# A change to a kernel

A Trainium2 kernel in raw Bass. Each change is traced through the code before it is run; then its result is given, and at the end why.

## The inputs

From the reference program:

~~~python
D_MODEL = 1024
BATCH = 1
SEQ = 256
DEPTH = 2
GRID_W = 64
CTX_LEN = 256
HEAD_DIM = 64
MIX_WIDTH = D_MODEL
RET_WIDTH = MIX_WIDTH // 4
SSD_WIDTH = MIX_WIDTH // 2
NA_WIDTH = MIX_WIDTH - RET_WIDTH - SSD_WIDTH
RET_HEADS = RET_WIDTH // HEAD_DIM
RET_DK = HEAD_DIM
SSD_HEADS = SSD_WIDTH // HEAD_DIM
SSD_HEADDIM = HEAD_DIM
SSD_GROUPS = 2
SSD_STATE = 64
SSD_CONV = 3
NA_HEADS = NA_WIDTH // HEAD_DIM
NA_WIN_ROWS = 8
NA_WIN_COLS = 16
NA_QBLOCK_COLS = 16
NA_KEY_COLS = NA_QBLOCK_COLS + NA_WIN_COLS
SCAN_CHUNK = 128
N_EXPERTS = 16
N_GROUPS = 4
EXPERTS_PER_GROUP = N_EXPERTS // N_GROUPS
TOP_K = 2
D_EXPERT = D_MODEL // 2
ROPE_BASE = 10000.0
EPS = 1e-6
IN_COLS = 4 * RET_WIDTH + 2 * SSD_WIDTH + 2 * SSD_GROUPS * SSD_STATE + 2 * SSD_HEADS + 3 * NA_WIDTH
SSD_XBC = SSD_WIDTH + 2 * SSD_GROUPS * SSD_STATE
SSD_XB = SSD_WIDTH + SSD_GROUPS * SSD_STATE
kernel_name = "hybrid_prefix_retention_ssd_natten_moe"
~~~

The reference program's inputs, by name, type and shape:

~~~text
x: float32 [1, 256, 1024]
c: float32 [1, 1024]
ctx: float32 [1, 256, 1024]
c_ctx: float32 [1024]
w_mod: float32 [2, 1024, 6144]
b_mod: float32 [2, 6144]
norm_mix: float32 [2, 1024]
norm_ffn: float32 [2, 1024]
w_in: float32 [2, 1024, 3088]
w_out: float32 [2, 1024, 1024]
ret_decay_f: float32 [2, 4]
ret_decay_b: float32 [2, 4]
ssd_conv_w: float32 [2, 3, 768]
ssd_conv_b: float32 [2, 768]
ssd_dt_bias_f: float32 [2, 8]
ssd_dt_bias_b: float32 [2, 8]
ssd_a_log_f: float32 [2, 8]
ssd_a_log_b: float32 [2, 8]
ssd_d: float32 [2, 8]
ssd_norm: float32 [2, 512]
na_q_norm: float32 [2, 64]
na_k_norm: float32 [2, 64]
na_rpb: float32 [2, 4, 15, 31]
router_w: float32 [1024, 16]
router_b: float32 [16]
w_gate: float32 [2, 16, 1024, 512]
w_up: float32 [2, 16, 1024, 512]
w_down: float32 [2, 16, 512, 1024]
~~~

## The kernel

This version passes the check below. Parts that the changes do not touch are left out, as marked.

~~~python
from contextlib import ExitStack
import math
import numpy as np
import concourse.bass as bass
from concourse import mybir
F32 = mybir.dt.float32
U32 = mybir.dt.uint32
I32 = mybir.dt.int32
ALU = mybir.AluOpType
ACT = mybir.ActivationFunctionType
AX = mybir.AxisListType
P = 128
D = 1024
KD = D // P
DEPTH = 2
GRID = 64
CTX = 256
SEQ = 256
TOK = CTX + SEQ
NT = TOK // P
# ... lines 21 to 24 left out
NE = 16
FE = 512
# ... lines 27 to 34 stand in the diff
N_MOD = 12
N_OUT = 2
SLOT = 4096
C_ID, C_LE, C_GT, C_GE, C_LT, C_ONE, C_DRET = (P * i for i in range(7))
# ... lines 39 to 75 left out
def trunk(nc, ins, out):
    x, ctx_in = ins["x"], ins["ctx"]
    es = ExitStack()
    with es:
        sems = {}
        def S(name):
            if name not in sems:
                sems[name] = es.enter_context(nc.semaphore(name))
            return sems[name]
        def per_layer(name, l):
            T = len(tiles(l))
            jobs = in_jobs(l)
            a, d = emptied(jobs, len(jobs))
            table = {
                "mod_pe": mod_units(l), "mod_row": mod_units(l), "in_pe": len(jobs), "in_act": a, "in_dve": d, "out_pe": N_OUT * T, "res_dve": N_OUT * T,
                "a_sq": NT, "a_hn": NT, "a_tr": KD, "a_evac": KD // 2, "a_evac_dve": KD // 2, "f_sq": T, "f_hn": T, "f_tr": KD, "f_evac": KD // 2, "f_evac_dve": KD // 2,
                "conv_dve": 6, "conv_act": 6, "x_tr": 5, "x_evac": 5, "ret_tr": NT, "ret_evac": NT, "rope": 2,
                "na_sq": NT, "na_ss": NT, "na_norm": NT, "naT_tr": NT, "naT_evac": NT,
# ... lines 94 to 100 stand in the diff
            table.update({"h_end0": T // 2, "h_end1": T // 2})
            table.update(dict.fromkeys(("mf_dve", "mb_pool", "diag_pe"), 2 * T))
            table.update(dict.fromkeys(("s_pe", "mx_dve", "p_act", "pt_pe", "pt_dve", "pv_pe"), NA_H * T))
            table.update({"turn_pe": KD, "turn_act": KD, "f_stored": 16, "chosen_dve": 1, "pos_pe": 1, "rounds_dve": 1, "order_dve": 1})
            table.update(dict.fromkeys(("mod_turned", "mod_evac", "modA", "a_ms", "a_rs", "f_ms", "f_rs", "pad_zero", "na_ms", "na_rs",
                                        "dt_abs", "dt_ln", "nA_act", "loga", "cum_pe", "ex_act", "row0_pe",
                                        "row1_pe", "rt_pe", "rt_act", "rt_tr", "acc_zero"), 1))
            return table[name]
        def upto(name, l, n):
            return n + sum(per_layer(name, m) for m in range(l))
        def sb(name, *shape):
            return es.enter_context(nc.sbuf_tensor(name, [P, *shape], F32))
        h = sb("h", NT, D)
        featT = sb("featT", KD, TOK)
        tokA = sb("tokA", NT, D)
# ... lines 116 to 120 left out
        mod = sb("mod", DEPTH, 48, 2)
# ... lines 122 to 147 left out
        qk = carve(NT, 512)
        XV = carve(NT, NH * HD)
        at = cursor[0]
        nqk = carve(NT, 512)
# ... lines 152 to 154 left out
        nav = carve(NT, 256)
        BCT = carve(2, TOK)
        Bt = carve(NT, P)
        retT = carve(4, TOK)
        naT = carve(4, TOK)
# ... lines 160 to 167 left out
        xpad = carve(6, 2, CTX + 2)
        y = carve(NH, HD)
# ... lines 170 to 175 stand in the diff
        Mret = carve(RET_H, P)
        sU = carve(2, P)
# ... lines 178 to 183 left out
        diag = carve(2, D)
        grow = carve(2, D)
# ... lines 186 to 198 left out
        EX = carve(288)
# ... lines 200 to 242 left out
        ps = es.enter_context(nc.psum_tensor("ps", [P, 8, 512], F32))
        ident = const[:, C_ID:C_ID + P]
# ... lines 245 to 257 left out
        def heads(ap, n):
            return ap.rearrange("p (a b) -> p a b", a=n)
# ... lines 260 to 267 left out
        def triangle_rows(dst, a, m, tri):
            return (dst.rearrange("p (g h) c -> p g h c", g=2), spread2(a, P),
# ... lines 270 to 274 left out
        def tiles(l):
            return list(range(NT)) if l < DEPTH - 1 else [2, 3]
        def in_jobs(l):
# ... lines 278 to 287 stand in the diff
            return a, upto - a
# ... lines 289 to 295 stand in the diff
            return [d for d in (0, 1) if (d, t) not in ((0, 0), (1, 1))]
        def att_units(l):
# ... lines 298 to 300 left out
        def dve_jobs_done(l, name, i):
            jobs = in_jobs(l)
            n = next(n for n, q in enumerate(jobs) if q[0] == name and q[2] == i and q[3] == "D")
            return emptied(jobs, n + 1)[1]
        N_FIRST = 4
        STREAMS = [[(0, n) for n in range(N_FIRST)]]
        for l in range(DEPTH):
            STREAMS.append([(l, n) for n in range(N_FIRST, N_MOD)]
                           + [(l + 1, n) for n in range(N_FIRST) if l + 1 < DEPTH])
        def mod_width(l):
            return 512 if l == 0 else 256
        def mod_units(l):
            return len(STREAMS[l]) * 512 // mod_width(l)
        def mod_row(l, u):
            return ps[:, 6 + u % 2, :] if l == 0 else ps[:, 5, 0:256]
# ... lines 316 to 329 stand in the diff
                at = ns + per_point * (3 * n + point)
                return range(at, at + per_point)
            left = mod_units(l) - first_att
            return range(first_att + left * n // na, first_att + left * (n + 1) // na)
        def static_pieces():
            p = []
# ... lines 336 to 342 stand in the diff
        def slot_of(piece):
            g = static_pieces().index(piece)
            return (2, 3, 4, 1)[g] if g < len(STREAMS[0]) else g % 2
        def stream_of(piece):
            return next(n for n, q in enumerate(STREAMS) if piece[1:] in q)
        def landed(piece):
            ps_ = static_pieces()
            return 16 * sum(slot_of(q) == slot_of(piece) for q in ps_[:ps_.index(piece) + 1])
        def use_of(piece):
            kind, l, n = piece
            if kind == "mod":
                st = stream_of(piece)
                return "mod_pe", st, (STREAMS[st].index((l, n)) + 1) * 512 // mod_width(st)
            if kind == "in":
                return "in_pe", l, 1 + max(i for i, j in enumerate(in_jobs(l)) if j[0] == IN_PIECES[n][0])
# ... lines 358 to 395 left out
        def _(sp):
            sp.dma_start(const[:, :], ins["consts"]).then_inc(S("ld_const"), 16)
            sp.dma_start(condT[:, :, :], ins["condT"]).then_inc(S("ld_cond"), 16)
            def load_tokens():
                sp.dma_start(h[:, 0:2, :], ctx_in.rearrange("(t p) d -> p t d", p=P)).then_inc(S("ld_h0"), 16)
                sp.dma_start(h[:, 2:4, :], x.rearrange("(t p) d -> p t d", p=P)).then_inc(S("ld_h1"), 16)
            def load_rest():
                sp.dma_start(rw[:, :, :], ins["router_w"].rearrange("(k p) e -> p k e", p=P)).then_inc(S("ld_rw"), 16)
                rbt = ins["router_b"]
                sp.dma_start(rb[:, :], bass.AP(rbt.tensor, 0, [[0, P], [1, NE]])).then_inc(S("ld_rb"), 16)
                for l in range(DEPTH):
                    sp.dma_start(colp[:, l, :], ins["colp"][l]).then_inc(S("ld_colp"), 16)
            def load_static(piece):
# ... lines 409 to 412 left out
                sp.dma_start(slots[k][:, 0:KD * w], src).then_inc(S(f"piece{k}"), 16)
            def layer_rows(l):
                rp = ins["rowp"]
                sp.dma_start(rowp, bass.AP(rp.tensor, l * N_ROWP, [[0, P], [1, N_ROWP]])).then_inc(S("ld_rowp"), 16)
                sp.dma_start(bias.rearrange("p a b c -> p (a b c)"), ins["bias"][l]).then_inc(S("ld_bias"), 16)
            for l in range(DEPTH):
                nt = len(tiles(l))
                mine = [q for q in static_pieces() if l == (max(stream_of(q) - 1, 0) if q[0] == "mod" else q[1])]
                if l > 0:
                    sp.wait_ge(S("up_pe"), (first + R) * NE)
                for m, piece in enumerate(mine):
                    if l > 0 and m == 2:
                        for w in ("h_end0", "h_end1"):
                            sp.wait_ge(S(w), upto(w, l - 1, len(tiles(l - 1)) // 2))
                        layer_rows(l)
                    if before(piece) is not None and not (l > 0 and m < 2):
# ... lines 429 to 434 stand in the diff
                        load_rest()
                        layer_rows(l)
                def load_expert(e, c, j):
                    slot = 3 * c + j
                    src = (ins["w_gate"], ins["w_up"], ins["w_down"])[j]
                    w = src[l, e] if isinstance(e, int) else src[l, bass.ds(e, 1)].rearrange("o p c -> (o p) c")
                    sp.dma_start(slots[slot], w).then_inc(S(f"slot{slot}"), 16)
                sp.wait_ge(S("na_out"), upto("na_out", l, nt))
# ... lines 443 to 445 left out
                for n in range(N_OUT):
                    name, ll, value = use_of(("out", l, n))
                    sp.wait_ge(S(name), upto(name, ll, value))
                load_expert(0, 0, 0)
                load_expert(0, 0, 1)
                sp.wait_ge(S("zero_pool"), 1)
# ... lines 452 to 454 left out
                sp.wait_ge(S("order_dve"), upto("order_dve", l, 1))
                with sp.Fori(1, R * (NE // 2)) as i:
                    for c in range(2):
                        e = sp.value_load(order_i[0:1, bass.ds((i % (NE // 2)) * 2 + c, 1)], min_val=0, max_val=NE - 1)
                        for j, name in enumerate(("gate_pe", "up_pe", "dn_pe")):
                            sp.wait_ge(S(name), first * NE + i * 2 + (c - 1))
                            load_expert(e, c, j)
            sp.wait_ge(S("no_row"), 16 * DEPTH)
            for t in range(2):
                w = ("h_end0", "h_end1")[t]
                sp.wait_ge(S(w), upto(w, DEPTH - 1, 1))
                sp.dma_start(out[P * t:P * t + P, :], h[:, 2 + t, :]).then_inc(S("stored"), 16)
            sp.wait_ge(S("stored"), 32)
        @block.tensor
        def _(pe):
            mm = nc.tensor.matmul
            tr = nc.tensor.transpose
            pe.wait_ge(S("ld_const"), 16)
            def piece(q, w=512):
# ... lines 474 to 481 left out
            def mod_unit(l, u):
                n, c = divmod(u * mod_width(l), 512)
                q = ("mod", *STREAMS[l][n])
                if c == 0:
                    pe.wait_ge(S(f"piece{slot_of(q)}"), landed(q))
# ... lines 487 to 518 left out
            def project(l):
                jobs = in_jobs(l)
                pe.wait_ge(S("a_evac"), upto("a_evac", l, KD // 2))
                pe.wait_ge(S("a_evac_dve"), upto("a_evac_dve", l, KD // 2))
                for n, (name, kind, i, _) in enumerate(jobs):
# ... lines 524 to 526 left out
                    if n == 0 or jobs[n - 1][0] != name:
                        pe.wait_ge(S(f"piece{slot_of(('in', l, p))}"), landed(("in", l, p)))
                    if n >= 4:
                        a, d = emptied(jobs, n - 3)
                        pe.wait_ge(S("in_act"), upto("in_act", l, a))
# ... lines 532 to 534 left out
                    if kind == "f":
                        c = P * (i % 4)
                        lo = 0 if (l < DEPTH - 1 or i != 5) else CTX
                        for k in range(KD):
                            o = mm(bank[:, lo:TOK], W[:, k, c:c + P], featT[:, k, lo:TOK],
                                   start=k == 0, stop=k == KD - 1)
                    elif kind == "dt":
                        for t in range(NT):
                            for k in range(KD):
                                o = mm(bank[:, 16 * t:16 * t + 16], featT[:, k, P * t:P * t + P], W[:, k, 256:272],
                                       start=k == 0, stop=k == KD - 1)
                    else:
                        lo, hi = cols_needed(l, name, i)
                        for k in range(KD):
                            o = mm(bank[:, lo:hi], featT[:, k, P * i:P * i + P], W[:, k, lo:hi],
                                   start=k == 0, stop=k == KD - 1)
# ... lines 551 to 558 stand in the diff
                    pe.wait_ge(S("conv_act"), upto("conv_act", l, {4: 1, 5: 2}.get(f, f + 3)))
                    if n >= 2:
                        pe.wait_ge(S("x_evac"), upto("x_evac", l, n - 1))
                    src = BCT[:, 0, :] if f == 4 else xT[:, f, :]
                    for t in range(NT):
                        i = tr(ps[:, 4 + n % 2, P * t:P * t + P], src[:, P * t:P * t + P], ident)
                    i.then_inc(S("x_tr"), 1)
                for t in range(NT):
                    full = t in tiles(l)
                    if t >= 2:
                        pe.wait_ge(S("rope"), upto("rope", l, t - 1))
                        pe.wait_ge(S("ret_evac"), upto("ret_evac", l, t - 1))
                    for b in range(0 if full else 2, 4):
                        i = tr(ps[:, 6 + t % 2, P * b:P * b + P], qk[:, t, P * b:P * b + P], ident)
                    i.then_inc(S("ret_tr"), 1)
# ... lines 574 to 586 stand in the diff
                f, b = Aall[:, 0:NT * 2:2, :], Aall[:, 1:NT * 2:2, :]
                pe.wait_ge(S("x_evac"), upto("x_evac", l, 5))
                for n, (tri, a) in enumerate(((LE, f), (GE, b), (GT, f), (LT, b))):
                    mm(ps[:, 4, 48 * n:48 * n + 48], tri, a, start=True, stop=True)
                mm(ps[:, 4, 192:288], ONE, Aall[:, :, :], start=True, stop=True).then_inc(S("cum_pe"), 1)
            def states(l):
                pe.wait_ge(S("x_evac"), upto("x_evac", l, 5))
                pe.wait_ge(S("ret_evac"), upto("ret_evac", l, NT))
                for n, (d, t) in enumerate(STATE_STEPS):
# ... lines 596 to 599 left out
                    for g in range(2):
                        mm(bank[64 * g:64 * g + 64, 0:256], Bt[:, t, 64 * g:64 * g + 64],
# ... lines 602 to 606 left out
                    i.then_inc(S("st_pe"), 1)
                    for u in mod_at(l + 1, "state", n):
                        mod_unit(l + 1, u)
            def scan_tile(l, n, t):
# ... lines 611 to 616 left out
                for hf in range(2):
                    mm(ps[:, 6 + hf, :], GT, rf[:, 4 * hf:4 * hf + 4, :], start=True, stop=False)
                    i = mm(ps[:, 6 + hf, :], LT, rbk[:, 4 * hf:4 * hf + 4, :], start=False, stop=True)
# ... lines 620 to 624 left out
                for g in range(2):
                    s = slice(64 * g, 64 * g + 64)
                    mm(ps[:, 6 + g, 0:P], BCT[s, 0, c], BCT[s, 1, c], start=True, stop=True)
                for r in range(RET_H):
                    s = slice(64 * (r % 2), 64 * (r % 2) + 64)
                    o = P * (1 + r // 2)
                    i = mm(ps[:, 6 + r % 2, o:o + P], retT[s, 2 + r // 2, c], retT[s, r // 2, c],
                           start=True, stop=True)
                i.then_inc(S("sc_pe"), 1)
# ... lines 634 to 640 stand in the diff
                        s = slice(64 * g, 64 * g + 64)
                        for place in (0, 2):
                            mm(scan_out(1 + d, g, place, 2), BCT[s, 1, c], Hs[s, d, t, HD * place:HD * (place + 2)],
                               start=True, stop=True)
                    for r in range(RET_H):
                        s = slice(64 * (r % 2), 64 * (r % 2) + 64)
                        mm(scan_out(1 + d, r % 2, 4 + r // 2), retT[s, r // 2, c],
# ... lines 648 to 651 left out
                for g in range(2):
                    pe.wait_ge(S("mf_dve"), upto("mf_dve", l, 2 * n + g + 1))
                    pe.wait_ge(S("mb_pool"), upto("mb_pool", l, 2 * n + g + 1))
                    for j in range(4):
                        hd = 4 * g + j
                        o = scan_out(0, g, j)
                        mm(o, Mf[:, g, j, :], Vf[:, hd, :], start=True, stop=False)
                        i = mm(o, Mb[:, g, j, :], Vb[:, hd, :], start=False, stop=True)
                    i.then_inc(S("diag_pe"), 1)
                pe.wait_ge(S("mret_dve"), upto("mret_dve", l, n + 1))
                for r in range(RET_H):
                    g, o = r // 2, 256 + 64 * (r % 2)
                    i = mm(scan_out(0, g, 4 + r % 2), Mret[:, r, :], XV[:, t, 384 * g + o:384 * g + o + 64],
# ... lines 665 to 667 left out
                    mod_unit(l + 1, u)
            def scan(l):
# ... lines 670 to 680 stand in the diff
                def scores(n):
                    t, hd = un[n]
# ... lines 683 to 687 left out
                    i = mm(ps[:, n % 2, 0:keys], naT[s, hd // 2, P * t:P * t + P], naT[s, 2 + hd // 2, 0:keys],
                           start=True, stop=not lat)
                    if lat:
                        j = 2 - 2 * (t - 2)
                        pe.wait_ge(S("ld_bias"), upto("ld_bias", l, 16))
                        i = mm(ps[:, n % 2, CTX:TOK], ident, bias[:, hd, j:j + 4, :], start=False, stop=True)
                    i.then_inc(S("s_pe"), 1)
                def turn(n):
# ... lines 696 to 700 left out
                    for b in range(nk):
                        i = tr(ps[:, 2 + n % 2, P * b:P * b + P], Pm[:, n % 2, P * b:P * b + P], ident)
                    i.then_inc(S("pt_pe"), 1)
                def values(n):
                    t, hd = un[n]
# ... lines 706 to 711 stand in the diff
                        i = mm(ps[:, 4 + 2 * (tile % 2), 64 * hd:64 * hd + 64], PT[:, n % 2, b, :],
                               nav[:, b, 64 * hd:64 * hd + 64], start=b == 0, stop=b == nk - 1)
# ... lines 714 to 726 left out
            def output(l):
# ... lines 728 to 739 left out
                for half in range(N_OUT):
                    p = ("out", l, half)
                    pe.wait_ge(S(f"piece{slot_of(p)}"), landed(p))
# ... lines 743 to 785 left out
            def places(l):
# ... lines 787 to 789 left out
                mm(ps[:, 2, 0:n], ONE, chosen[:, 0:4 * len(tiles(l)), :], start=True, stop=True).then_inc(S("pos_pe"), 1)
# ... lines 791 to 871 left out
                    down(r, NE - 1)
            modulation(0)
# ... lines 874 to 881 stand in the diff
                norm_transpose(l, "f", tiles(l))
                router(l)
# ... lines 884 to 887 left out
        def _(act):
            A = nc.scalar.activation
            chain = [0]
            def link(ins):
                chain[0] += 1
                ins.then_inc(S("act_chain"), 1)
# ... lines 894 to 896 left out
            A(silT[:, :, 0:2], condT[:, :, :], ACT.Silu).then_inc(S("sil"), 1)
            def mod_rows(l, units):
                for u in units:
                    act.wait_ge(S("mod_pe"), upto("mod_pe", l, u + 1))
                    A(mod_copy(l, u), mod_row(l, u), ACT.Identity).then_inc(S("mod_row"), 1)
            def square_rows(l, which, ts):
                for t in ts:
# ... lines 904 to 908 left out
                    A(tokA[:, t, :], h[:, t, :], ACT.Square, accum_out=stat[:, t:t + 1]).then_inc(S(which + "_sq"), 1)
            def norm_evac(l, which, ts):
                m = 0 if which == "a" else 1
                act.wait_ge(S("modA"), upto("modA", l + m, 1))
                for k in range(0, KD, 2):
                    act.wait_ge(S(which + "_tr"), upto(which + "_tr", l, k + 1))
                    for seg in (segs(l) if which == 'f' else [0, 1]):
                        c = slice(CTX * seg, CTX * seg + CTX)
                        i = A(featT[:, k, c], ps[:, 1 + k % 4, c], ACT.Identity,
                              scale=modA[:, l, m, k, seg:seg + 1], bias=mod[:, l, 24 * m + k, seg:seg + 1])
                    i.then_inc(S(which + "_evac"), 1)
            def project(l):
                jobs = in_jobs(l)
                act.wait_ge(S("pad_zero"), upto("pad_zero", l, 1))
# ... lines 923 to 928 stand in the diff
                        if l < DEPTH - 1 or i != 5:
                            A(xpad[:, i, :, 1:CTX + 1], heads(bank, 2), ACT.Identity).then_inc(S("in_act"), 1)
                        else:
                            A(xpad[:, i, 1, 1:CTX + 1], bank[:, CTX:TOK], ACT.Identity).then_inc(S("in_act"), 1)
                    elif name == "ret_vg":
                        o = A(ret(XV[:, i, :], HD).rearrange("p g (j c) -> p j g c", j=2),
                              bank[:, 0:256].rearrange("p (j g c) -> p j g c", j=2, g=2), ACT.Identity)
                        if i in tiles(l):
                            o = A(tokA[:, i, 0:256], bank[:, 256:512], ACT.Silu)
# ... lines 938 to 943 stand in the diff
                    if f == 5 and l == DEPTH - 1:
                        dst = dst[:, CTX:TOK]
                    A(dst, dst, ACT.Silu).then_inc(S("conv_act"), 1)
            def na_norm(l):
                for t in range(NT):
                    lo = 0 if t in tiles(l) else 256
                    act.wait_ge(S("in_dve"), upto("in_dve", l, dve_jobs_done(l, "na_qk", t)))
                    if t > 0:
                        act.wait_ge(S("na_ss"), upto("na_ss", l, t))
                    A(sq[:, lo:512], nqk[:, t, lo:512], ACT.Square).then_inc(S("na_sq"), 1)
            def turn_scan_operands(l):
                for n, f in enumerate((4, 0, 1, 2, 3)):
                    act.wait_ge(S("x_tr"), upto("x_tr", l, n + 1))
                    src = heads(ps[:, 4 + n % 2, :], NT)
                    c = P * f + P * (f // 2)
                    dst = Bt[:, :, :] if f == 4 else XV[:, :, c:c + P]
                    A(dst, src, ACT.Identity).then_inc(S("x_evac"), 1)
                for t in range(NT):
                    lo = 0 if t in tiles(l) else 2
                    act.wait_ge(S("ret_tr"), upto("ret_tr", l, t + 1))
                    A(retT[:, lo:4, P * t:P * t + P], heads(ps[:, 6 + t % 2, :], 4)[:, lo:4, :],
                      ACT.Identity).then_inc(S("ret_evac"), 1)
            def turn_na_operands(l):
# ... lines 967 to 973 stand in the diff
                A(nA[:, :, :], heads(rowp[:, R_DEC:R_DEC + 24], 2), ACT.Exp).then_inc(S("nA_act"), 1)
                act.wait_ge(S("dt_abs"), upto("dt_abs", l, 1))
# ... lines 976 to 984 stand in the diff
                    mod_rows(l + 1, mod_at(l + 1, "state", n))
                def decays(n):
# ... lines 987 to 990 left out
                    A(E[:, :, :], heads(flat(6, 1024), SSD_H), ACT.Exp).then_inc(S("e_act"), 1)
# ... lines 992 to 995 left out
                for n in range(len(ts)):
# ... lines 997 to 1000 left out
                    A(heads(sq, 2), ssd(line(y2), HD), ACT.Square,
                      accum_out=stat[:, 8 + n:9 + n]).then_inc(S("yss_act"), 1)
# ... lines 1003 to 1008 stand in the diff
                    act.wait_ge(S("mx_dve"), upto("mx_dve", l, n + 1))
                    if n >= 2:
                        act.wait_ge(S("pt_pe"), upto("pt_pe", l, n - 1))
                    A(Pm[:, n % 2, 0:keys], ps[:, n % 2, 0:keys], ACT.Exp, bias=nmx[:, n:n + 1],
                      accum_out=nsum[:, n:n + 1]).then_inc(S("p_act"), 1)
                    mod_rows(l + 1, mod_at(l + 1, "unit", n))
            def mixT(l):
                ts = tiles(l)
                lo, hi = P * ts[0], P * ts[-1] + P
                for k in range(KD):
                    act.wait_ge(S("mix_tr"), upto("mix_tr", l, k + 1))
                    A(featT[:, k, lo:hi], ps[:, 6 + k % 2, lo:hi], ACT.Identity).then_inc(S("mixT"), 1)
            def gate_rows(l, which):
                act.wait_ge(S(f"row{which}_pe"), upto(f"row{which}_pe", l, 1))
                for seg in segs(l):
                    A(grow[:, seg, :], flat(2 * seg, 1024), ACT.Identity).then_inc(S(f"row{which}"), 1)
            def affinities(l):
                ts = tiles(l)
                act.wait_ge(S("rt_pe"), upto("rt_pe", l, 1))
                A(affT[:, P * ts[0]:TOK], ps[0:NE, 0, P * ts[0]:TOK], ACT.Sigmoid).then_inc(S("rt_act"), 1)
            def turn_back(l):
                ts = tiles(l)
                act.wait_ge(S("f_tr"), upto("f_tr", l, KD))
                for k in range(KD):
                    act.wait_ge(S("turn_pe"), upto("turn_pe", l, k + 1))
                    A(tokA[:, ts[0]:NT, P * k:P * k + P], heads(ps[:, 4 + k % 4, :], NT)[:, ts[0]:NT, :],
                      ACT.Identity).then_inc(S("turn_act"), 1)
# ... lines 1036 to 1038 left out
            def experts(l):
# ... lines 1040 to 1044 left out
                def turned_x(r, u):
# ... lines 1046 to 1048 left out
                    A(XT[:, u % 2, :, :], heads(flat(5, 1024), KD), ACT.Identity).then_inc(S("xT_act"), 1)
                def silu(r, q):
# ... lines 1051 to 1054 left out
                    A(hs[:, 0:n], ps[:, 0, 0:n], ACT.Silu).then_inc(S("hs_act"), 1)
                def turned_h(r, q):
# ... lines 1057 to 1060 left out
                    A(hT[:, 0:n, :], heads(ps[:, 2, 0:P * n], n), ACT.Identity).then_inc(S("hT_act"), 1)
# ... lines 1062 to 1085 left out
            for l in range(DEPTH):
# ... lines 1087 to 1089 left out
                square_rows(l, "a", range(NT))
                if l == 0:
# ... lines 1092 to 1101 stand in the diff
                square_rows(l, "f", tiles(l))
                gate_rows(l, 1)
# ... lines 1104 to 1108 left out
        def _(dve):
            V = nc.vector
            chain = [0]
            def link(ins):
                chain[0] += 1
                ins.then_inc(S("dve_chain"), 1)
                dve.wait_ge(S("dve_chain"), chain[0])
            def after(ins, name, l, n):
                ins.then_inc(S(name), 1)
# ... lines 1118 to 1148 left out
            def norm_evac(l, which):
                m = 0 if which == "a" else 1
                dve.wait_ge(S("modA"), upto("modA", l + m, 1))
                for k in range(1, KD, 2):
                    dve.wait_ge(S(which + "_tr"), upto(which + "_tr", l, k + 1))
                    for seg in (segs(l) if which == "f" else [0, 1]):
                        c = slice(CTX * seg, CTX * seg + CTX)
                        i = V.tensor_scalar(featT[:, k, c], ps[:, 1 + k % 4, c], modA[:, l, m, k, seg:seg + 1],
                                            mod[:, l, 24 * m + k, seg:seg + 1], ALU.mult, ALU.add)
                    i.then_inc(S(which + "_evac_dve"), 1)
            def project(l):
                jobs = in_jobs(l)
                for n, (name, kind, i, eng) in enumerate(jobs):
                    if eng != "D":
# ... lines 1163 to 1165 left out
                    if kind == "dt":
                        dve.wait_ge(S("ld_rowp"), upto("ld_rowp", l, 16))
                        V.tensor_tensor(dtr.rearrange("p (t d) h -> p t (d h)", t=NT), heads(bank[:, 0:64], NT),
                                        repeat(rowp[:, R_DTB:R_DTB + 16], NT), ALU.add).then_inc(S("in_dve"), 1)
                        dve.wait_ge(S("in_dve"), upto("in_dve", l, 1))
                        V.scalar_tensor_tensor(dta[:, :, :], dtr[:, :, :], -1.0, dtr[:, :, :], ALU.mult, ALU.max
                                               ).then_inc(S("dt_abs"), 1)
# ... lines 1173 to 1179 stand in the diff
                        ret_triangle(l)
                        na_squares(l)
                        chunk_weights(l)
            def convolve(l):
                for n, f in enumerate((4, 5, 0, 1, 2, 3)):
                    dve.wait_ge(S("in_act"), upto("in_act", l, n + 1))
                    full = l < DEPTH - 1 or f != 5
                    dst = heads(xT[:, f, :] if f < 4 else BCT[:, f - 4, :], 2)
                    sg = slice(0, 2) if full else slice(1, 2)
                    w = [colp[:, l, L_CW + 3 * f + j:L_CW + 3 * f + j + 1] for j in range(3)]
                    src = [xpad[:, f, sg, j:j + CTX] for j in range(3)]
                    link(V.tensor_scalar(dst[:, sg, :], src[0], w[0], colp[:, l, L_CB + f:L_CB + f + 1],
                                         ALU.mult, ALU.add))
                    link(V.scalar_tensor_tensor(dst[:, sg, :], src[1], w[1], dst[:, sg, :], ALU.mult, ALU.add))
                    V.scalar_tensor_tensor(dst[:, sg, :], src[2], w[2], dst[:, sg, :], ALU.mult, ALU.add
                                           ).then_inc(S("conv_dve"), 1)
            def na_squares(l):
                ts = tiles(l)
                for t in range(NT):
                    lo = 0 if t in ts else 4
# ... lines 1200 to 1206 left out
            def na_scale(l):
                dve.wait_ge(S("na_rs"), upto("na_rs", l, 1))
                for t in range(NT):
                    lo = 0 if t in tiles(l) else 4
                    v = heads(nqk[:, t, :], 8)[:, lo:8, :]
                    link(V.tensor_tensor(v, v, spread(rs[:, t, lo:8], HD), ALU.mult))
                    V.tensor_tensor(v, v, heads(rowp[:, R_NQK:R_NQK + 512], 8)[:, lo:8, :], ALU.mult
                                    ).then_inc(S("na_norm"), 1)
# ... lines 1215 to 1237 left out
            def chunk_weights(l):
                dve.wait_ge(S("ex_act"), upto("ex_act", l, 1))
# ... lines 1240 to 1248 left out
            def states(l):
                def weigh(n):
                    d, t = STATE_STEPS[n]
                    if n > 0:
                        dve.wait_ge(S("st_pe"), upto("st_pe", l, n))
# ... lines 1254 to 1256 left out
                for n, (d, t) in enumerate(STATE_STEPS):
                    if n + 1 < len(STATE_STEPS):
                        weigh(n + 1)
                    else:
                        dve.wait_ge(S("st_pe"), upto("st_pe", l, n + 1))
# ... lines 1262 to 1306 left out
            def scan_tail(l, n):
# ... lines 1308 to 1311 left out
                V.tensor_tensor(y2s, ys, heads(tokA[:, t, 256:768], 2), ALU.mult).then_inc(S("yz_dve"), 1)
# ... lines 1313 to 1371 left out
            def gate_diag(l, which):
                for seg in segs(l):
                    c = 24 * which + 16
                    V.tensor_tensor(heads(diag[:, seg, :], KD), repeat(ident, KD),
                                    spread(mod[:, l, c:c + 8, seg], P), ALU.mult).then_inc(S(f"diag{which}"), 1)
# ... lines 1377 to 1470 left out
            def experts(l):
# ... lines 1472 to 1512 left out
                def rows_of_round(r):
                    STEPS = 18
                    counted = [0]
                    def step(ins):
                        counted[0] += 1
                        ins.then_inc(S("row_steps"), 1)
# ... lines 1519 to 1543 left out
                def add_rows(n_round, lo, hi):
                    for q in range(lo, hi):
# ... lines 1546 to 1549 left out
                        V.scalar_tensor_tensor(tokA[:, t0 + t, :], back[q % 4], gate2[:, n, t0 + t:t0 + t + 1],
                                               tokA[:, t0 + t, :], ALU.mult, ALU.add).then_inc(S("acc_dve"), 1)
# ... lines 1552 to 1575 left out
                for n, t in enumerate(ts):
                    V.tensor_tensor(tokA[:, t, :], tokA[:, t, :], grow[:, t // 2, :], ALU.mult
                                    ).then_inc(S("ffn_dve"), 1)
                    if n % 2 == 1:
                        dve.wait_ge(S("ffn_dve"), upto("ffn_dve", l, n + 1))
                        V.tensor_tensor(h[:, t, :], h[:, t, :], tokA[:, t, :], ALU.add).then_inc(S("h_end1"), 1)
# ... lines 1582 to 1600 left out
        def _(pool):
            G = nc.gpsimd
            chain = [0]
            def link(ins):
                chain[0] += 1
                ins.then_inc(S("pool_chain"), 1)
# ... lines 1607 to 1609 left out
            def rope(l):
                for n, t in enumerate((2, 3)):
                    pool.wait_ge(S("in_dve"), upto("in_dve", l, dve_jobs_done(l, "ret_qk", t)))
# ... lines 1613 to 1652 left out
            def scan_tail(l, n):
# ... lines 1654 to 1656 left out
                G.tensor_tensor(dx.rearrange("p (g h) c -> p g h c", g=2),
                                ssd(XV[:, t, :], HD).rearrange("p g (h c) -> p g h c", h=4),
                                spread2(heads(rowp[:, R_D:R_D + SSD_H], 2), HD), ALU.mult).then_inc(S("dx_pool"), 1)
# ... lines 1660 to 1702 left out
            for l in range(DEPTH):
# ... lines 1704 to 1720 left out
                pool.wait_ge(S("ld_rowp"), upto("ld_rowp", l, 16))
# ... lines 1722 to 1743 left out
def _layout(i):
# ... lines 1745 to 1751 left out
    w_in = np.asarray(i["w_in"])
# ... lines 1753 to 1773 left out
def kernel(**inputs):
# ... lines 1775 to 1778 left out
    ins = {k[3:]: nc.dram_tensor(k, v.shape, mybir.dt.from_np(v.dtype), kind="ExternalInput").ap()
# ... lines 1780 to 1784 left out
~~~

## The check

Each version is built for the chip and then run in the instruction-level simulator with its race detector on. The run must end, and the outputs must be finite and agree with the reference within bounds. A version can fail by a data race, a semaphore race, a deadlock, NaN or inf, wrong values, a read of memory that it has not written, or a refusal by the build. The simulator fills memory that was never written with NaN and refuses most reads of bytes that still belong to an earlier tile. The race detector takes semaphore waits and drains, with what follows from them, as order. Queue order serves between TensorE's matmuls and transposes, except in the row-tile case below; on another engine it does not order a compute instruction's write after an earlier compute instruction's read, whatever the distance. It also counts as data races, when nothing orders them, two engines on one PSUM bank and 32-partition quadrant, reads included; two matmuls from different row tiles of one tiling mode into one bank and quadrant; and two Pool instructions in which different Q7 cores both read or both write the same 16 partitions, the cores being counted from each operand's start partition. A wait on an engine's compute instruction covers its earlier compute instructions. Most reads of SBUF or PSUM bytes last written under another tensor's name are refused, padding included.

## Change 1, to the kernel above

~~~diff
--- before.py
+++ after.py
@@ -27,8 +27,9 @@
 EPS = 1e-6
 SCALE = HD ** -0.5
 NEG = -1e30
-IN_PIECES = (("bc_dt", 2048, 272), ("x", 1536, 512), ("ret_qk", 0, 512), ("ret_vg", 512, 512),
-             ("z", 1024, 512), ("na_qk", 2320, 512), ("na_v", 2832, 256))
+IN_PIECES = (("bc_dt", 2048, 272), ("x", 1536, 512), ("ret_qk", 0, 512), ("na_qk", 2320, 512),
+             ("ret_vg", 512, 512), ("z", 1024, 512), ("na_v", 2832, 256))
+N_IN = len(IN_PIECES) - 1
 BIG = 8
 SMALL_CAP = P // 2
 NO_ROW = BIG * P + (NE - BIG) * SMALL_CAP
@@ -94,7 +95,7 @@
                 "rf_dve": T + 1, "rb_pool": T + 1, "seg_pe": T + 1, "e_act": T + 1,
                 "vw_dve": 6, "st_pe": 6, "h_dve": 6, "mix_tr": KD, "mixT": KD,
                 "diag0": len(segs(l)), "row0": len(segs(l)), "diag1": len(segs(l)), "row1": len(segs(l)),
-                "ld_rowp": 16, "ld_bias": 16,
+                "ld_rowp": 16, "ld_bias": 16, "ld_nvw": 16, "nv_pe": NT, "nv_act": NT // 2,
             }
             table.update(dict.fromkeys(("sc_pe", "sl_dve", "mret_dve", "v_pool", "y_pe", "comb_dve", "dx_pool", "yz_dve",
                                         "yss_act", "gn_ms", "gn_rs", "na_out", "ffn_dve"), T))
@@ -170,6 +171,7 @@
         y2 = carve(NH, HD)
         Pm = carve(2, 512)
         sq = Pm[:, 0, :]
+        nvw = qk.rearrange("p t c -> p (t c)").rearrange("p (k c) -> p k c", k=KD)
         at_gate = cursor[0]
         E = carve(SSD_H, P)
         Eret = carve(RET_H, P)
@@ -278,10 +280,9 @@
             jobs = [("bc_dt", "f", 4, "A"), ("bc_dt", "f", 5, "A"), ("bc_dt", "dt", 0, "D")]
             jobs += [("x", "f", f, "A") for f in range(4)]
             jobs += [("ret_qk", "t", t, "D") for t in range(NT)]
+            jobs += [("na_qk", "t", t, "D") for t in range(NT)]
             jobs += [("ret_vg", "t", t, "A") for t in range(NT)]
             jobs += [("z", "t", t, "A") for t in tiles(l)]
-            jobs += [("na_qk", "t", t, "D") for t in range(NT)]
-            jobs += [("na_v", "t", t, "D") for t in range(NT)]
             return jobs
         def emptied(jobs, upto):
             a = sum(j[3] == "A" for j in jobs[:upto])
@@ -289,7 +290,7 @@
         def cols_needed(l, piece, t):
             full = l < DEPTH - 1 or t >= 2
             return {"ret_qk": (0 if full else 256, 512), "ret_vg": (0, 512 if full else 256),
-                    "z": (0, 512), "na_qk": (0 if full else 256, 512), "na_v": (0, 256)}[piece]
+                    "z": (0, 512), "na_qk": (0 if full else 256, 512)}[piece]
         STATE_STEPS = ((0, 0), (1, 1), (0, 1), (1, 0), (0, 2), (1, 3))
         STATE_NEXT = {(0, 0): 1, (0, 1): 2, (0, 2): 3, (1, 1): 0, (1, 0): 3, (1, 3): 2}
         def dirs_of(t):
@@ -316,14 +317,18 @@
         def mod_lag(l):
             return 2 if l == 0 else 1
         def mod_copy(l, u):
+            if l > 0 and u < mods_in_scan(l):
+                return tokA[:, u % 4, 768:768 + mod_width(l)]
             at = 512 * (u % 4)
             return featT.rearrange("p k c -> p (k c)")[:, at:at + mod_width(l)]
         def mod_columns(l):
             return ps[:, 5, 384:480]
+        def mods_in_scan(l):
+            return len(STATE_STEPS) - 2 + 3 * len(tiles(l - 1))
         def mod_at(l, step, n, point=0):
             ns, na = len(STATE_STEPS) - 2, len(att_units(l - 1))
             per_point = 1
-            first_att = ns + per_point * 3 * len(tiles(l - 1))
+            first_att = mods_in_scan(l)
             if step == "state":
                 return range(n - 2, n - 1) if n >= 2 else range(0)
             if step == "tile":
@@ -336,7 +341,7 @@
             for l in range(DEPTH):
                 if l == 0:
                     p += [("mod", *q) for q in STREAMS[0]]
-                p += [("in", l, n) for n in range(len(IN_PIECES))]
+                p += [("in", l, n) for n in range(N_IN)]
                 p += [("mod", *q) for q in STREAMS[l + 1]]
                 p += [("out", l, n) for n in range(N_OUT)]
             return p
@@ -429,6 +434,9 @@
                         name, ll, value = use_of(before(piece))
                         sp.wait_ge(S(name), upto(name, ll, value))
                     load_static(piece)
+                    if piece == ("mod", *STREAMS[l + 1][3]):
+                        sp.wait_ge(S("st_pe"), upto("st_pe", l, 6))
+                        sp.dma_start(nvw.rearrange("p k c -> p (k c)"), ins[f"w_in{N_IN}"][l]).then_inc(S("ld_nvw"), 16)
                     if l == 0 and m == 0:
                         load_tokens()
                     if l == 0 and m == len(STREAMS[0]) - 1:
@@ -551,8 +559,10 @@
                     o.then_inc(S("in_pe"), 1)
                     if (name, i) == ("na_qk", 1):
                         turn_scan_operands(l)
-                    if (name, i) == ("na_v", 0):
+                    if (name, i) == ("ret_vg", 1):
                         decay_sums(l)
+                    if (name, i) == ("z", tiles(l)[len(tiles(l)) // 2 - 1]):
+                        turn_na_operands(l)
             def turn_scan_operands(l):
                 pe.wait_ge(S("in_dve"), upto("in_dve", l, dve_jobs_done(l, "ret_qk", NT - 1)))
                 for n, f in enumerate((4, 0, 1, 2, 3)):
@@ -574,13 +584,14 @@
             def turn_na_operands(l):
                 jobs = in_jobs(l)
                 pe.wait_ge(S("in_dve"), upto("in_dve", l, emptied(jobs, len(jobs))[1]))
+                pe.wait_ge(S("ret_evac"), upto("ret_evac", l, NT))
                 for t in range(NT):
                     full = t in tiles(l)
                     pe.wait_ge(S("na_norm"), upto("na_norm", l, t + 1))
                     if t >= 2:
                         pe.wait_ge(S("naT_evac"), upto("naT_evac", l, t - 1))
                     for b in range(0 if full else 2, 4):
-                        i = tr(ps[:, t % 2, P * b:P * b + P], nqk[:, t, P * b:P * b + P], ident)
+                        i = tr(ps[:, 6 + t % 2, P * b:P * b + P], nqk[:, t, P * b:P * b + P], ident)
                     i.then_inc(S("naT_tr"), 1)
             def decay_sums(l):
                 pe.wait_ge(S("loga"), upto("loga", l, 1))
@@ -634,7 +645,7 @@
                 if n > 0:
                     pe.wait_ge(S("comb_dve"), upto("comb_dve", l, n))
                 else:
-                    pe.wait_ge(S("naT_evac"), upto("naT_evac", l, NT))
+                    pe.wait_ge(S("in_act"), upto("in_act", l, emptied(in_jobs(l), len(in_jobs(l)))[0]))
                 for d in dirs_of(t):
                     pe.wait_ge(S("h_dve"), upto("h_dve", l, 6))
                     for g in range(2):
@@ -670,11 +681,19 @@
                 pe.wait_ge(S("ret_evac"), upto("ret_evac", l, NT))
                 pe.wait_ge(S("rf_dve"), upto("rf_dve", l, 1))
                 pe.wait_ge(S("rb_pool"), upto("rb_pool", l, 1))
+                pe.wait_ge(S("naT_evac"), upto("naT_evac", l, NT))
                 mm(ps[:, 6, :], GT, rf[:, 0:4, :], start=True, stop=False)
                 mm(ps[:, 6, :], LT, rbk[:, 0:4, :], start=False, stop=True).then_inc(S("seg_pe"), 1)
                 states(l)
                 for n, t in enumerate(tiles(l)):
                     scan_tile(l, n, t)
+            def na_values(l):
+                pe.wait_ge(S("ld_nvw"), upto("ld_nvw", l, 16))
+                for t in range(NT):
+                    for k in range(KD):
+                        i = mm(ps[:, 6 + t // 2, 256 * (t % 2):256 * (t % 2) + 256], featT[:, k, P * t:P * t + P], nvw[:, k, :],
+                               start=k == 0, stop=k == KD - 1)
+                    i.then_inc(S("nv_pe"), 1)
             def attention(l):
                 un = att_units(l)
                 pe.wait_ge(S("comb_dve"), upto("comb_dve", l, len(tiles(l))))
@@ -706,6 +725,8 @@
                     nk = NT if t >= 2 else 2
                     pe.wait_ge(S("pt_dve"), upto("pt_dve", l, n + 1))
                     tile = n // NA_H
+                    if n == 0:
+                        pe.wait_ge(S("nv_act"), upto("nv_act", l, NT // 2))
                     if n % NA_H == 0 and tile >= 2:
                         pe.wait_ge(S("na_out"), upto("na_out", l, tile - 1))
                     for b in range(nk):
@@ -874,8 +895,8 @@
             for l in range(DEPTH):
                 norm_transpose(l, "a", range(NT), range(4 if l == 0 else 0, KD))
                 project(l)
-                turn_na_operands(l)
                 scan(l)
+                na_values(l)
                 attention(l)
                 output(l)
                 gate_rows(l, 1)
@@ -923,6 +944,14 @@
                 for n, (name, kind, i, eng) in enumerate(jobs):
                     if eng != "A":
                         continue
+                    if (name, i) == ("ret_vg", 0):
+                        convolved(l)
+                        softplus(l)
+                        turn_scan_operands(l)
+                        na_norm(l)
+                    if (name, i) == ("z", tiles(l)[0]):
+                        act.wait_ge(S("cum_pe"), upto("cum_pe", l, 1))
+                        A(EX, ps[:, 4, 0:288], ACT.Exp).then_inc(S("ex_act"), 1)
                     act.wait_ge(S("in_pe"), upto("in_pe", l, n + 1))
                     bank = ps[:, n % 4, :]
                     if kind == "f":
@@ -938,6 +967,9 @@
                         o.then_inc(S("in_act"), 1)
                     else:
                         A(tokA[:, i, 256:768], bank, ACT.Silu).then_inc(S("in_act"), 1)
+                    if (name, i) == ("z", tiles(l)[len(tiles(l)) // 2 - 1]):
+                        turn_na_operands(l)
+            def convolved(l):
                 for n, f in enumerate((4, 5, 0, 1, 2, 3)):
                     act.wait_ge(S("conv_dve"), upto("conv_dve", l, n + 1))
                     dst = xT[:, f, :] if f < 4 else BCT[:, f - 4, :]
@@ -967,7 +999,7 @@
                 for t in range(NT):
                     lo = 0 if t in tiles(l) else 2
                     act.wait_ge(S("naT_tr"), upto("naT_tr", l, t + 1))
-                    A(naT[:, lo:4, P * t:P * t + P], heads(ps[:, t % 2, :], 4)[:, lo:4, :],
+                    A(naT[:, lo:4, P * t:P * t + P], heads(ps[:, 6 + t % 2, :], 4)[:, lo:4, :],
                       ACT.Identity).then_inc(S("naT_evac"), 1)
             def softplus(l):
                 act.wait_ge(S("ld_rowp"), upto("ld_rowp", l, 16))
@@ -976,9 +1008,6 @@
                 link(A(dta[:, :, :], dta[:, :, :], ACT.Exp, scale=-1.0))
                 A(dta[:, :, :], dta[:, :, :], ACT.Ln, bias=1.0).then_inc(S("dt_ln"), 1)
             def scan(l):
-                act.wait_ge(S("cum_pe"), upto("cum_pe", l, 1))
-                A(EX, ps[:, 4, 0:288], ACT.Exp).then_inc(S("ex_act"), 1)
-                turn_na_operands(l)
                 act.wait_ge(S("seg_pe"), upto("seg_pe", l, 1))
                 A(Eret[:, :, :], heads(ps[:, 6, :], 4), ACT.Exp).then_inc(S("e_act"), 1)
                 for n in range(len(STATE_STEPS)):
@@ -1003,6 +1032,10 @@
                     if n + 1 < len(ts):
                         for point in (1, 2):
                             mod_rows(l + 1, mod_at(l + 1, "tile", n + 1, point))
+            def na_values(l):
+                for b in range(NT // 2):
+                    act.wait_ge(S("nv_pe"), upto("nv_pe", l, 2 * b + 2))
+                    A(nav[:, 2 * b:2 * b + 2, :], heads(ps[:, 6 + b, :], 2), ACT.Identity).then_inc(S("nv_act"), 1)
             def attention(l):
                 for n, (t, hd) in enumerate(att_units(l)):
                     keys = TOK if t >= 2 else CTX
@@ -1092,10 +1125,8 @@
                     mod_rows(0, range(mod_units(0)))
                 norm_evac(l, "a", range(NT))
                 project(l)
-                softplus(l)
-                turn_scan_operands(l)
-                na_norm(l)
                 scan(l)
+                na_values(l)
                 attention(l)
                 mixT(l)
                 gate_rows(l, 0)
@@ -1173,7 +1204,7 @@
                         convolve(l)
                         continue
                     lo, hi = cols_needed(l, name, i)
-                    dst = {"ret_qk": qk, "na_qk": nqk, "na_v": nav}[name]
+                    dst = {"ret_qk": qk, "na_qk": nqk}[name]
                     V.tensor_copy(dst[:, i, lo:hi], bank[:, lo:hi]).then_inc(S("in_dve"), 1)
                     if (name, i) == ("na_qk", NT - 1):
                         log_decays(l)
~~~

### Trace

1. Hunks in order.
- `IN_PIECES`: na_qk moves to index 3, ret_vg to 4, z to 5; `N_IN` = 6.
- Table: `ld_nvw` 16, `nv_pe` 4, `nv_act` 2 per layer.
- `nvw`: a view of `qk`, [P, 8, 256].
- `in_jobs`, `cols_needed`: na_qk before ret_vg, na_v gone.
- `mod_copy`: scan units go to `tokA[:, u % 4, 768:1024]`; `mods_in_scan` added.
- `static_pieces`: six in-pieces per layer.
- SP: `nvw` load after the fourth mod piece of the stream, behind `st_pe` 6.
- PE: `decay_sums` after ret_vg 1; `turn_na_operands` within z, on banks 6/7; first scan tile waits `in_act`; scan waits `naT_evac`; `na_values` added; `values` waits `nv_act`.
- ACT: `convolved`, softplus, transposes and squares move before ret_vg 0; EX before z; naT evacuation within z; `na_values` added.
- DVE: `nav` leaves the copy table.

2. Job numbers. Layer 0: bc 0,1; dt 2; x 3-6; ret_qk 7-10; na_qk 11-14; ret_vg 15-18; z 19-22. Layer 1 has z only at 19,20. Banks are `n % 4`, so layer 0 z sits in banks 3,0,1,2 and layer 1 z in 3,0. For n >= 4 PE waits for the first n-3 jobs.

3. Does the reordered projection deadlock? PE n=12 needs jobs[:9], met by DVE after `convolve`, which needs only six ACT jobs. PE then enters `turn_scan_operands`, wanting `conv_act`. ACT has done bc and x and stands in `convolved`, before `in_pe` 16. It supplies `conv_act`, then `x_evac` and `ret_evac`. `na_norm` on ACT wants na_qk copies through t=3; PE n=13,14 follow the transposes and need only DVE results. `na_ss` comes from DVE `na_squares`, ahead of `chunk_weights`. No cycle.

4. `chunk_weights` waits `ex_act`. ACT issues EX before z's first job, after `cum_pe` 1. PE issues the sums after n=16, wanting `loga` and `x_evac` 5, both available without z. PE n=19 needs jobs[:16], so ret_vg 0 only. Thus `ex_act` is reachable. `na_scale` has its call site left out; even if it follows `chunk_weights`, `na_norm` is available while PE stands in `turn_na_operands` after n=20. ACT by then needs `in_pe` 21, already incremented, and then `naT_tr`. In layer 1, `tiles(l)[0]` = 2, so the same pair sits at n=19. The two sides agree.

5. Banks 6/7 for naT. The previous user is ret_tr/ret_evac; `pe.wait_ge(S("ret_evac"), upto("ret_evac", l, NT))` closes it. The following user is the seg matmul on bank 6, behind the new `naT_evac` NT wait. Bank 4 goes from x transposes to sums behind `x_evac` 5.

6. Slots. Stream-0 mods use 2,3,4,1; layer 0 in-pieces g=4..9 use 0,1,0,1,0,1; mods g=10..21; out 22,23; layer 1 in starts at g=24, slot 0. Before, it started at 25, slot 1. The first two layer 1 loads skip the slot wait, but both still use slots 0 and 1, which the expert path released by `up_pe`. `landed` counts by the same list. The `w_in{n}` arrays are made in `_layout`, whose lines are left out; the tuple keeps seven entries, so index 6 is na_v if it enumerates them.

7. Can the SP stall at `st_pe` 6 starve PE? `STREAMS[l+1][3]` shares its slot with piece 1, whose use ends at `mod_pe` 4. `mod_at` gives units 0,1,2,3 at states 2,3,4,5, each after `i.then_inc(S("st_pe"), 1)`. So `mod_pe` 4 already implies `st_pe` 6. Pieces 0 and 1 landed before. Layer 1's stream has eight pieces, so index 3 exists. No cycle.

8. The `nvw` write against `qk`. 4*512 = 2048 floats equals 8*256. Readers and writers of `qk` are DVE copies, Pool rope, PE ret_tr and the PE matmuls of `states`. PE waited on in_dve and rope before ret_tr, and `st_pe` 6 covers its earlier transposes and the matmuls of `states`. PE reads after `ld_nvw` 16, then 32 in layer 1. Layer 1's `qk` writes come after `nvw` was read, through the attention chain. The view is of the same carved memory, so no change of tensor name.

9. featT must survive to `na_values`. Scan units are mods_in_scan(1) = 4+12 = 16 and mods_in_scan(2) = 4+6 = 10; all copy to tokA 768:1024, disjoint from ret_vg's 0:256 and z's 256:768. The earlier hn values there were read by transposes before `in_pe`, which ACT has waited on. Later units write featT on ACT only after `nv_pe` NT. Slot u%4 reuse keeps the old period. An attention write to those tokA columns would follow PV work, after PE has passed the one-unit lag.

10. `na_values`: bank 6 takes t=0,1 and bank 7 t=2,3, each output 256 fp32. A group at columns 0:256 is complete before the next start clears the bits, which by the Trainium skill's PSUM page leaves data alone. ACT reads bank 6 after `nv_pe` 2, when PE writes bank 7. The last scores in 6/7 were released by DVE waits in the scan, mret_dve among them. PV into bank 6 follows `nv_act` 2 at n == 0. Output in SBUF through ACT is legal.

11. What did the old order give that is now gone? `ret_evac` and `ex_act` used to imply all ACT projection jobs. XV's ret_vg columns are still written before `ex_act`, which DVE weights wait on. z in tokA is read in `scan_tail` after PE results, and PE waits all `in_act` in the first tile: 6+4+4 = 14 in layer 0, 12 more in layer 1. `scan_out` banks are covered by the same wait.

12. The states run before that wait. PE has `naT_evac` NT, which covers z 0 and z 1 but not z 2 (bank 1) or z 3 (bank 2) in layer 0. Do the states write bank 2? The bank line and its waits are left out. In the passing version naT evacuation on banks 0,1 was not waited on by the printed part of `states`, which suggests the state banks avoid 0 and 1. Bank 1 is then likely clear; bank 2 stays open. In layer 1 only z 3 (bank 0) trails, which is likely clear by the same inference. The PSUM page makes any same-bank, same-quadrant overlap a fault, so bank 2 would be a race; no printed line shows it.

13. Weighing: the printed lines show no fault. Slot counts, waits and lifetimes agree. The riskiest printed access is the `nvw` load over `qk`, closed by `sp.wait_ge(S("st_pe"), upto("st_pe", l, 6))`. The remaining risk is the state bank against z 3's evacuation in layer 0, a data race if bank 2 is used. The forecast is a pass, with that reservation.

Verdict before the run: it passes the check (chance of passing: 60 in 100).

### Result

The version passed the check. It also gave the right result on a Trainium2 chip.

## Why change 1 passed

A near version failed with a data race:

~~~text
PsumBankConflict: PSUM bank conflict (core 0): Activation READ(ps) and the earlier PE WRITE(ps) both use PSUM bank 6, partitions 0-31, and nothing orders them: the earlier instruction is PE instruction #725 and engine Activation is only synchronized with PE instructions through #717.
Prior Instruction I-1241 :  PE Matmult out=[dt.float32@ps_set+3328:[[4096, 128], [1, 256]]] in=[dt.float32@arena_set+1792:[[30368, 128], [1, 256]], dt.float32@featT_set+3712:[[4096, 128], [1, 128]]] start_tensor_calc=False stop_tensor_calc=True tile_size=(128, 128) tile_position=(0, 0)  update:S[nv_pe]++1
[cut]
~~~

From that version to this one:

~~~diff
--- before.py
+++ after.py
@@ -96,5 +96,5 @@
                 "vw_dve": 6, "st_pe": 6, "h_dve": 6, "mix_tr": KD, "mixT": KD,
                 "diag0": len(segs(l)), "row0": len(segs(l)), "diag1": len(segs(l)), "row1": len(segs(l)),
-                "ld_rowp": 16, "ld_bias": 16, "ld_nvw": 16, "nv_pe": NT, "nv_act": NT,
+                "ld_rowp": 16, "ld_bias": 16, "ld_nvw": 16, "nv_pe": NT, "nv_act": NT // 2,
             }
             table.update(dict.fromkeys(("sc_pe", "sl_dve", "mret_dve", "v_pool", "y_pe", "comb_dve", "dx_pool", "yz_dve",
@@ -727,5 +727,5 @@
                     tile = n // NA_H
                     if n == 0:
-                        pe.wait_ge(S("nv_act"), upto("nv_act", l, NT))
+                        pe.wait_ge(S("nv_act"), upto("nv_act", l, NT // 2))
                     if n % NA_H == 0 and tile >= 2:
                         pe.wait_ge(S("na_out"), upto("na_out", l, tile - 1))
@@ -1034,7 +1034,7 @@
                             mod_rows(l + 1, mod_at(l + 1, "tile", n + 1, point))
             def na_values(l):
-                for t in range(NT):
-                    act.wait_ge(S("nv_pe"), upto("nv_pe", l, t + 1))
-                    A(nav[:, t, :], ps[:, 6 + t // 2, 256 * (t % 2):256 * (t % 2) + 256], ACT.Identity).then_inc(S("nv_act"), 1)
+                for b in range(NT // 2):
+                    act.wait_ge(S("nv_pe"), upto("nv_pe", l, 2 * b + 2))
+                    A(nav[:, 2 * b:2 * b + 2, :], heads(ps[:, 6 + b, :], 2), ACT.Identity).then_inc(S("nv_act"), 1)
             def attention(l):
                 for n, (t, hd) in enumerate(att_units(l)):
~~~

The place most easily broken is `na_values`, where four outputs share two banks: `ps[:, 6 + t // 2, 256 * (t % 2):256 * (t % 2) + 256]`. PE writes t=0 and t=1 into bank 6, and t=2 and t=3 into bank 7, with no wait between them. ACT may therefore read a bank only after both of its writers. The line `act.wait_ge(S("nv_pe"), upto("nv_pe", l, 2 * b + 2))` demands that: counts 2 and 4 within the layer.

The near version waited for `t + 1` and read one half at a time. Its message shows the cost. Offset 3328 is 6*512 + 256, and the featT offset 3712 is 7*512 + 128, so PE #725 is the last matmul (k=7) of t=1. ACT was ordered only through #717, eight matmuls earlier, the end of t=0. The reader is likely the t=0 copy, whose columns 0:256 are disjoint from the write.

Disjoint columns do not help. The check counts two engines on one bank and quadrant, and the Trainium skill's PSUM page says that such accesses raise an error on trn2 and can corrupt data. With two copies instead of four, `nv_act` becomes `NT // 2` both in the table and in the PE wait, so PE still starts PV only after both copies.

The trace in hindsight. The forecast was right. Step 10 decided it: it placed t=0,1 in bank 6 and t=2,3 in bank 7, and had ACT read bank 6 after `nv_pe` 2 while PE writes bank 7. The recounts hold: 14 and 12 ACT jobs, 16 and 10 scan units, `mod_pe` 4 after `st_pe` 6. Step 12 left open whether the states use bank 2 beside z 3's evacuation in layer 0; the simulator pass settles that no unordered conflict stands there for the detector, but the bank line is still unseen. Steps 6 (`_layout`), 9 (later tokA writes), 10 (release of the last scores) and 12 leaned on left-out lines or inference; the right result settles that `w_in6` holds the na_v columns.

To carry over. When several matmul outputs are packed into one PSUM bank with no wait between them and another engine empties them, check that each read waits for the last PE write to that bank and quadrant, not merely for the columns it reads, and rescale the semaphore counts with the number of reads.
